# A change to a kernel

A Trainium2 kernel in raw Bass. Each change is traced through the code before it is run; then its result is given, and at the end why.

## The inputs

From the reference program:

~~~python
D_MODEL = 1024
BATCH = 1
SEQ = 1024
DEPTH = 2
HEAD_DIM = 64
A_HEADS = 4
A_QK = 2 * HEAD_DIM
A_V = 2 * HEAD_DIM
A_WIDTH = A_HEADS * A_V
B_HEADS = 8
B_DIM = HEAD_DIM
B_WIDTH = B_HEADS * B_DIM
DILATED_BRANCHES = ((128, 1), (512, 4), (2048, 16))
ATTN_BLOCK = 128
EVEN_IN = 2 * A_HEADS * A_QK + A_WIDTH + 3 * B_WIDTH
C_HEADS = 4
C_DK = D_MODEL // 2 // C_HEADS
C_DV = D_MODEL // C_HEADS
C_GATE_RANK = 16
C_TAU = 16.0
C_CHUNK = 64
ODD_IN = 2 * C_HEADS * C_DK + 2 * C_HEADS * C_DV + C_GATE_RANK
FFN_HIDDEN = -(-8 * D_MODEL // (3 * 256)) * 256
N_EVEN = (DEPTH + 1) // 2
N_ODD = DEPTH // 2
EPS = 1e-6
kernel_name = "hybrid_diffattn_dilated_gla_block"
f32 = jnp.float32
_drawn_inputs = setup_inputs
def setup_inputs(seed: int = 0) -> dict:
    key = jax.random.key(seed)
    ks = jax.random.split(key, 20)
    def w(k, shape, fan_in, gain=1.0):
        return jax.random.normal(k, shape, f32) * (gain * fan_in ** -0.5)
    return {
        "x": jax.random.normal(ks[0], (BATCH, SEQ, D_MODEL), f32),
        "c": jax.random.normal(ks[1], (BATCH, D_MODEL), f32),
        "ada_w": w(ks[2], (DEPTH, D_MODEL, 6 * D_MODEL), D_MODEL, 0.5),
        "ada_b": 0.01 * jax.random.normal(ks[3], (DEPTH, 6 * D_MODEL), f32),
        "norm_g": 1.0 + 0.02 * jax.random.normal(ks[4], (DEPTH, 4, D_MODEL), f32),
        "ev_w_in": w(ks[5], (N_EVEN, D_MODEL, EVEN_IN), D_MODEL),
        "ev_lambda": 0.1 * jax.random.normal(ks[6], (N_EVEN, 4, HEAD_DIM), f32),
        "ev_subln_g": 1.0 + 0.02 * jax.random.normal(ks[7], (N_EVEN, A_V), f32),
        "ev_w_out": w(ks[8], (N_EVEN, A_WIDTH + B_WIDTH, D_MODEL), A_WIDTH + B_WIDTH),
        "od_w_in": w(ks[9], (N_ODD, D_MODEL, ODD_IN), D_MODEL),
        "od_w_g2": w(ks[10], (N_ODD, C_GATE_RANK, C_HEADS * C_DK), C_GATE_RANK),
        "od_b_g2": 0.1 * jax.random.normal(ks[11], (N_ODD, C_HEADS * C_DK), f32),
        "od_head_g": 1.0 + 0.02 * jax.random.normal(ks[12], (N_ODD, C_DV), f32),
        "od_w_out": w(ks[13], (N_ODD, C_HEADS * C_DV, D_MODEL), C_HEADS * C_DV),
        "ffn_w_gate": w(ks[14], (DEPTH, D_MODEL, FFN_HIDDEN), D_MODEL),
        "ffn_w_up": w(ks[15], (DEPTH, D_MODEL, FFN_HIDDEN), D_MODEL),
        "ffn_w_down": w(ks[16], (DEPTH, FFN_HIDDEN, D_MODEL), FFN_HIDDEN),
    }
def setup_inputs(seed=0):
    import zlib
    import numpy as np
    out = dict(_drawn_inputs(seed))
    spreads = {}
    factors = {}
    for name, (base, spread) in spreads.items():
        noise = np.random.default_rng([zlib.crc32(name.encode()), seed]).standard_normal(out[name].shape)
        drawn = base * np.exp(spread * noise) if base else spread * noise
        out[name] = __import__('jax').numpy.asarray(drawn.astype(out[name].dtype))
    for name, factor in factors.items():
        out[name] = (out[name] * factor).astype(out[name].dtype)
    return out
~~~

## The kernel

This version passes the check below. Parts that the changes do not touch are left out, as marked.

~~~python
from contextlib import ExitStack
import math
import numpy as np
import concourse.bass as bass
from concourse import mybir
D = 1024
S = 1024
P = 128
KB = D // P
HALF = S // 2
A_HEADS, B_HEADS, HEAD_DIM = 4, 8, 64
C_HEADS, C_DK, C_DV, C_RANK, C_TAU = 4, 128, 256, 16, 16.0
# ... lines 13 to 36 left out
def trunk_kernel(nc, xT, cT, weights, ada_w, ada_bT, norm_gT, lam_p, subln_g, w_g2, b_g2, head_g,
# ... lines 38 to 41 left out
    with ctx:
        def sb(name, shape, dt=f32):
# ... lines 44 to 49 left out
        def here():
            return -(-nc.sbuf_base // 32) * 32
        at_x = here()
        x = sb("x", [P, KB, S])
        at_h = here()
# ... lines 55 to 61 left out
        at_ybuf = here()
        ybuf = sb("ybuf", [P, 8 * HALF])
        at_arena = here()
        arena = sb("arena", [P, 20736])
        glr = sb("glr", [P, S])
        rinv = sb("rinv", [P, 3, HALF])
        ident = sb("ident", [P, P])
        mean_w = sb("mean_w", [P, P])
        ones = sb("ones", [P, P])
        masks = sb("masks", [P, 8, P], u8)
        wg2 = sb("wg2", [P, P])
        bg2 = sb("bg2", [P, 1])
        cs = sb("cs", [P, KB])
        ada_b = sb("ada_b", [P, 96])
        mod = sb("mod", [P, 96])
        ng = sb("ng", [P, 64])
        gain = sb("gain", [P, 64])
        small = sb("small", [P, 128])
        ps = ctx.enter_context(nc.psum_tensor("ps", [P, 4096], f32))
        def bank(b, n=512):
            return ps[:, b * 512:b * 512 + n]
        y3 = ybuf[:, :].rearrange("p (k t) -> p k t", k=KB)
        yT = arena[:, 0:8192].rearrange("p (k t) -> p k t", k=KB)
        act = arena[:, 0:FB * HALF].rearrange("p (k t) -> p k t", k=FB)
        gate_buf = [arena[:, 11264:11776], arena[:, 19968:20480]]
        sq = arena[:, 11776:15872].rearrange("p (k t) -> p k t", k=KB)
        y_out1 = arena[:, 15872:19968].rearrange("p (k t) -> p k t", k=KB)
        ada_first = arena[:, 0:16384].rearrange("p (g u n) -> p g u n", g=2, u=KB)
        acc_first = arena[:, 16384:18432].rearrange("p (g n) -> p g n", g=2)
        lamv, mask_f = arena[:, 18432:18688], arena[:, 18688:19712]
        stage = arena[:, 0:1024].rearrange("p (s t) -> p s t", s=2)
        ada_raw = arena[:, 1024:3072].rearrange("p (s n) -> p s n", s=2)
        ada_acc = arena[:, 3072:6144].rearrange("p (g n) -> p g n", g=3)
        over = lambda name, cols, offset, dt: nc.alloc_sbuf_tensor_at(name, [P, cols], dt, offset=offset)
        h1_hi = over("h1_hi", 4096, at_arena, f32r)[:, :].rearrange("p (k t) -> p k t", k=KB)
        h1_lo = over("h1_lo", 4096, at_arena + 16384, f32r)[:, :].rearrange("p (k t) -> p k t", k=KB)
        hh, hl = [h_hi, h1_hi], [h_lo, h1_lo]
        sq1 = over("sq1", 4096, at_h, f32)[:, :].rearrange("p (k t) -> p k t", k=KB)
        pr_flat = over("pr_flat", 4096, at_x, f32)
        wt_flat = over("wt_flat", 4096, at_x + 16384, f32)
        qk_flat = [over("qk_flat0", 4096, at_arena + 32768, f32r), over("qk_flat1", 4096, at_ybuf, f32r)]
        q_high, q_low, k_high, k_low = ([t[:, 1024 * i:1024 * i + 1024] for t in qk_flat] for i in range(4))
        v_sb = arena[:, 12288:13312]
        v_tok = arena[:, 13312:14336].rearrange("p (n d) -> p n d", d=P)
        bias = arena[:, 14336:16384].rearrange("p (c k) -> p c k", c=2)
        dist = arena[:, 16384:17408]
        mask_bias = arena[:, 17408:18432]
        ada_two = arena[:, 18432:20480].rearrange("p (s n) -> p s n", s=2)
        junk = arena[:, 20480:20608]
        acc_one = rinv[:, 0:2, :].rearrange("p c t -> p (c t)")
        y_st_hi, y_st_lo = (t[:, :, :].rearrange("p c t -> p (c t)") for t in (a_hi, a_lo))
        keys = lambda t: t.rearrange("p (k q) -> p k q", q=P)
        wT = [[keys(wt_flat[:, 2048 * i + 1024 * c:2048 * i + 1024 * c + 1024]) for c in range(2)] for i in range(2)]
        pr = [pr_flat[:, t:t + 2048].rearrange("p (c k) -> p c k", c=2) for t in (0, 2048)]
        o_sb = glr[:, :].rearrange("p (n d) -> p n d", d=P)
        gq = arena[:, 8192:9216]
        gk = arena[:, 9216:10240]
        gvr = arena[:, 10240:12288].rearrange("p (b t) -> p b t", b=2)
        gb = arena[:, 12288:13312]
        gd = arena[:, 13312:14336]
        g_dif = [gd, ybuf[:, 2048:3072]]
        gx = arena[:, 14336:16384].rearrange("p (s t) -> p s t", s=2)
        attnT = arena[:, 16384:17408].rearrange("p (n i) -> p n i", i=P)
        qe = arena[:, 17408:18432]
        ke = arena[:, 18432:19456]
        ke_tok = arena[:, 19456:20480].rearrange("p (n d) -> p n d", d=P)
        state = arena[:, 20480:20736]
        gv_tok = ybuf[:, 0:2048].rearrange("p (n d) -> p n d", d=C_DV)
        go = ybuf[:, 2048:4096].rearrange("p (n d) -> p n d", d=C_DV)
        mx, nmx, rs = small[:, 0:16], small[:, 16:32], small[:, 32:48]
        r0, ms = small[:, 48:64], small[:, 64:72]
        coef, neglam = small[:, 72:73], small[:, 73:74]
        slope = small[:, 74:76]
        lam2 = small[:, 76:78]
        eps_c = small[:, 78:79]
        sub_g = small[:, 79:80]
        hg = small[:, 80:82]
        eblast = small[:, 82:90]
        unused = small[:, 90:91]
        s_const, s_x = sem("consts_loaded"), [sem("x_loaded0"), sem("x_loaded1")]
        ada_big = [sem(f"ada_first{i}") for i in range(4)]
        raw_full = [sem("raw_full0"), sem("raw_full1")]
        hi_done, lo_done = sem("w_hi_done"), sem("w_lo_done")
        unit_used = sem("unit_used")
        free0, free1 = sem("bank0_free"), sem("bank1_free")
        st_done = sem("proj_stored")
        ah_done, al_done = sem("a_hi_done"), sem("a_lo_done")
        dn_done, dn_ev0, dn_ev1 = sem("down_done"), sem("down_read_act"), sem("down_read_dve")
        xn_done, hh_done, hl_done = sem("xn_done"), sem("h_hi_done"), sem("h_lo_done")
        sq_done, ssum_done, mean_done = sem("square_done"), sem("square_summed"), sem("mean_done")
        root_done, rinv_done, x_upd = sem("root_done"), sem("rinv_done"), sem("x_updated")
        ada_full = [sem("ada_full0"), sem("ada_full1")]
        ada_used, acc_done, ada_mm, mod_done = sem("ada_used"), sem("ada_summed"), sem("ada_mm"), sem("mod_done")
# ... lines 155 to 161 left out
        s_read = [sem("scores_read0"), sem("scores_read1")]
# ... lines 163 to 232 left out
        def _(sp):
            sp.sem_inc(st_done, 16)
            sp.dma_start(cs[:, :], cT).then_inc(s_const, 16)
            sp.dma_start(ada_b[:, :], ada_bT).then_inc(s_const, 16)
            sp.dma_start(ng[:, :], norm_gT).then_inc(s_const, 16)
            sp.dma_start(ident[:, :], identity).then_inc(s_const, 16)
# ... lines 239 to 293 left out
            def attention():
                raw(0)
                raw(1)
                sp.wait_ge(mod_done, 1)
# ... lines 298 to 304 left out
                for b in range(HEADS):
# ... lines 306 to 319 left out
                    if b == 7:
                        sp.wait_ge(ch_done, 48)
                        sp.wait_ge(y_stored, 32 * 7)
                        for half in range(2):
                            t = slice(half * HALF, (half + 1) * HALF)
# ... lines 325 to 333 left out
                for half in range(2):
                    t = slice(half * HALF, (half + 1) * HALF)
                    sp.dma_start(x[:, :, t], x_in[:, :, t]).then_inc(x_again, 16)
            def gated():
                sp.wait_ge(st_done, 16 * 2 * PAIRS_IN + 16)
                sp.wait_ge(hl_done, 8 * (h_job(1, 0, 1) + 1))
                sp.wait_ge(mod_done, 9)
# ... lines 341 to 399 left out
        def _(pe):
            pe.sem_inc(unit_used, 2)
            pe.sem_inc(pv_done, 1)
            def unit(use, s, b, job=None, high=h_hi, low=h_lo, y_new=False, done=unit_used):
# ... lines 404 to 415 left out
                for k in range(KB):
                    mm = pe.matmul(bank(b), w_lo[:, s, k * P:(k + 1) * P], high[:, k, :], start=False, stop=k == KB - 1)
                mm.then_inc(done, 1)
# ... lines 419 to 440 left out
                            if layer == 0:
                                unit(use + 2 * i + s, (use + s) % 2, 2 * (i % 2) + s, None, hh[half], hl[half],
                                     y_new=half == i == s == 0)
                            else:
                                unit(use + 2 * i + s, (use + s) % 2, 2 * (i % 2) + s, job if i == s == 0 else None)
                            if post and (i, s) == (0, 1):
                                mean(*post[0])
                            if pre and (i, s) == (PAIRS_OUT - 1, 0):
                                mean(*pre)
                    return
                two_pairs(use, tiles, 0, job, {("in", 1, 0): 1, ("ffn", 0, 1): 0, ("ffn", 1, 1): 2}.get((phase, layer, half)))
                if post:
                    mean(*post[0])
                at = 1
                if pre:
                    two_pairs(use, tiles, 1, None)
                    two_pairs(use, tiles, 2, None)
                    mean(*pre)
                    at = 3
                with pe.Fori(at, n // 2) as i:
                    two_pairs(use, tiles, i, None)
            def mean(layer, kind, half):
                n = stat_job(layer, kind, half)
                if n < 2:
                    pe.wait_ge(sq_done, n + 1)
                    for k in range(KB):
                        mm = pe.matmul(bank((7, 5)[n]), mean_w[:, :], (y3, sq1)[n][:, k, :], start=k == 0, stop=k == KB - 1)
                    mm.then_inc(mean_done, 1)
                    return
                pe.wait_ge(ssum_done, n - 1)
                pe.wait_ge(root_done, n)
                pe.matmul(bank(7), mean_w[:, :], rinv[:, rinv_slot(kind, half), :], start=True, stop=True)\
                    .then_inc(mean_done, 1)
            def ada_turn(n, groups, acc=ada_acc):
                pe.wait_ge(acc_done, n + 1)
                if n:
                    pe.wait_ge(mod_done, n)
                for g in range(groups):
                    for m in range(KB):
# ... lines 480 to 485 stand in the diff
                    pe.wait_ge((ta_free, td_free)[lane], group)
                    for n in range(4):
                        m = 4 * lane + n
                        mm = pe.transpose(bank(4 + lane)[:, n * P:(n + 1) * P], v_sb[:, m * P:(m + 1) * P], ident[:, :])
                    mm.then_inc((ta_done, td_done)[lane], 1)
            def scores(n, b, slot):
                pe.wait_ge(s_read[0], 8 * b + n + 1)
                pe.wait_ge(s_read[1], 8 * b + n + 1)
                if n == 0:
                    pe.wait_ge(qk_lo, 4 * b + 4)
                W = 256 * ((n + 2) // 2)
                for k0 in range(0, W, 512):
                    w = min(512, W - k0)
                    for term, (q, k) in enumerate(((q_high, k_high), (q_low, k_high), (q_high, k_low))):
                        for c in range(2):
                            rows = slice(64 * c, 64 * c + 64)
                            mm = pe.matmul(ps[:, c * 1024 + k0:c * 1024 + k0 + w],
                                           q[slot][rows, n * P:(n + 1) * P], k[slot][rows, k0:k0 + w],
                                           start=term == 0, stop=term == 2)
                            if term == 2 and k0 + w == W:
                                mm.then_inc(s_done[c], 1)
            def attention_block(kind, b, slot, last=False):
                before = lambda t: events(b, t)
                def turn_weights(n, part=0):
                    count = [lane_count(kind, n, lane) + part for lane in range(2)]
                    if kind == 0:
                        pe.wait_ge(w_done, 8 * b + n + 1 + 1)
                    for c, lane, k0, m in lanes(kind, n):
                        if kind == 1 and k0 != 4 * part:
                            continue
                        if kind == 1:
                            pe.wait_ge(exp_done, 16 * b + 2 * n + c + 1 + 1)
                        pe.wait_ge((ta_free, td_free)[lane], before(count[lane]) + 1)
                        for i in range(m):
                            mm = pe.transpose(bank(4 + lane)[:, i * P:(i + 1) * P],
                                              pr[n % 2][:, c, (k0 + i) * P:(k0 + i + 1) * P], ident[:, :])
                        mm.then_inc((ta_done, td_done)[lane], 1)
                        count[lane] += 1
                def weigh(n):
# ... lines 525 to 532 stand in the diff
                                           v_tok[:, kb, :], start=kb == 0, stop=kb == n)
                    mm.then_inc(pv_done, 1)
                def turn_out():
                    if kind == 0:
                        pe.wait_ge(o_ready, b + 1)
                    else:
                        pe.wait_ge(o_done, 8 * b + 8 + 1)
                    for lane in range(2):
                        pe.wait_ge((ta_free, td_free)[lane], before(LANE[kind] + (not last)))
                        for n in range(4):
                            mm = pe.transpose(bank(4 + lane)[:, n * P:(n + 1) * P], o_sb[:, 4 * lane + n, :], ident[:, :])
                        mm.then_inc((ta_done, td_done)[lane], 1)
                scores(1, b, slot)
                for n in range(8):
                    if kind == 1:
# ... lines 548 to 553 stand in the diff
                        turn_weights(n)
                        if n:
                            weigh(n - 1)
                    elif n > 3:
                        turn_weights(n, 1)
                    if n < 6 and not last:
                        chunk(6 * (b + 1) + n)
                        if (b, n) == (6, 5):
                            pe.drain().then_inc(unit_used, 24)
                weigh(7)
                if not last:
                    turn_v(b + 1, before(LANE[kind]))
                    scores(0, b + 1, 1 - slot)
                turn_out()
            def attention():
                for c in range(6):
                    chunk(c)
                turn_v(0, 1)
                scores(0, 0, 0)
# ... lines 573 to 579 stand in the diff
                pe.wait_ge(free0, T_OUT[1] + 1)
                pe.wait_ge(free1, T_OUT[1] + 1)
                pe.wait_ge(glr_done, 2)
                pe.wait_ge(mod_done, 9)
                with pe.Fori(0, C_HEADS) as h:
                    pe.wait_ge(g_w, 32 * h + 32)
                    pe.wait_ge(g_yt, 4 * h + 1)
                    for n in range(2):
                        mm = pe.matmul(bank(n), wg2[:, :], glr[:, n * 512:(n + 1) * 512], start=True, stop=True)
                    mm.then_inc(g_z, 1)
                    pe.wait_ge(g_v, 16 * h + 16)
                    pe.wait_ge(g_or, 8 * h + 1)
                    pe.wait_ge(g_st, 8 * h + 1)
                    for n in range(4):
                        for i in range(2):
                            for b in range(2):
                                m = 2 * n + i
                                mm = pe.transpose(bank(4 + n)[:, i * 256 + b * P:i * 256 + (b + 1) * P],
                                                  gvr[:, b, m * P:(m + 1) * P], ident[:, :])
                        mm.then_inc(g_vt, 1)
                    pe.wait_ge(g_zread, 2 * h + 2)
                    for j in range(LEVELS + 1):
                        pe.wait_ge(g_x, 8 * h + j + 1)
                        pe.wait_ge(g_pred, 16 * h + 2 * max(0, j - 1) + 1)
                        for n in range(8):
                            t = slice(n * P, (n + 1) * P)
                            a, b = (gx[:, (j - 1) % 2, t], gx[:, (j - 1) % 2, t]) if j else (gk[:, t], gq[:, t])
                            mm = pe.matmul(bank(2 * (j % 2) + n // 4)[:, (n % 4) * P:(n % 4 + 1) * P], a, b,
                                           start=True, stop=True)
                        mm.then_inc(g_s, 1)
                        if j == 1:
                            pe.wait_ge(g_qk_done, 2 * h + 2)
                            for n in range(2):
                                pe.wait_ge(g_vtr, 4 * h + 4)
                                for i in range(4):
                                    m = 4 * n + i
                                    mm = pe.transpose(bank(4 + n)[:, i * P:(i + 1) * P], ke[:, m * P:(m + 1) * P], ident[:, :])
                                mm.then_inc(g_kt, 1)
                    pe.wait_ge(g_pred, 16 * h + 16 + 1)
                    pe.wait_ge(g_ktr, 2 * h + 2)
                    for n in range(8):
                        t = slice(n * P, (n + 1) * P)
# ... lines 622 to 628 left out
                        mm = pe.matmul(bank(4 + n % 2)[:, 0:C_DV], attnT[:, n, :], gv_tok[:, n, :], start=True, stop=n == 0)
                        if n:
                            pe.wait_ge(g_st, 8 * h + n + 1)
                            mm = pe.matmul(bank(4 + n % 2)[:, 0:C_DV], qe[:, t], state, start=False, stop=True)
                        mm.then_inc(g_o, 1)
                    for b in range(2):
                        for n in range(2):
                            pe.wait_ge(g_on, 2 * h + n + 1)
                            for i in range(4):
                                mm = pe.transpose(bank(2 * b + n)[:, i * P:(i + 1) * P],
                                                  go[:, 4 * n + i, b * P:(b + 1) * P], ident[:, :])
                            mm.then_inc(g_ot, 1)
                pe.wait_ge(g_yt, 4 * C_HEADS + 1)
            def down(layer, half):
# ... lines 643 to 647 left out
                def row(i, s, first, last):
                    u = use + 2 * i + s
                    slot = (use + s) % 2
                    cols = [slice(m * P, (m + 1) * P) for m in range(KB)]
                    pe.wait_ge(hi_done, u + 1)
                    pe.wait_ge(ah_done, FB * d + 2 * i + s + 1)
                    for m in range(KB):
                        pe.matmul(bank(m), w_hi[:, slot, cols[m]], a_hi[:, s, :], start=first, stop=False)
# ... lines 656 to 659 left out
                    for m in range(KB):
                        mm = pe.matmul(bank(m), w_lo[:, slot, cols[m]], a_hi[:, s, :], start=False, stop=last)
                    mm.then_inc(unit_used, 1)
# ... lines 663 to 673 left out
            ada_turn(0, 2, acc_first)
            for layer in range(2):
                if layer == 0:
                    attention()
                else:
                    for half in range(2):
# ... lines 680 to 684 left out
                        pe.matmul(bank(4)[:, 0:1], ident[:, :], ones[:, 0:1], start=True, stop=True).then_inc(glr_mm, 1)
                        ada_turn(7 + half, [3, 1][half])
# ... lines 687 to 696 left out
        def _(a):
# ... lines 698 to 709 left out
            def evict(c):
                u, half = chunk_of(c)
                b, j = divmod(u, 3)
                t = slice(half * HALF, (half + 1) * HALF)
# ... lines 714 to 740 left out
            def write_h(k, src, first_unit, norm=None):
                if k == 0:
                    a.wait_ge(unit_used, first_unit + 2)
                if norm:
# ... lines 745 to 748 left out
                    a.activation(dst[:, k, :], y3[:, k, :], ACT.Identity, bias=mod[:, sh:sh + 1]).then_inc(hh_done, 1)
# ... lines 750 to 791 left out
            def attention():
# ... lines 793 to 797 left out
                def block_(kind, b, slot, last):
# ... lines 799 to 805 left out
                    def exps(n):
                        for c in range(2):
                            a.wait_ge(nm_done, 8 * b + n + 1)
                            K = P * (n + 1)
                            a.activation(pr[n % 2][:, c, 0:K], pr[n % 2][:, c, 0:K], ACT.Exp, bias=nmx[:, 2 * n + c:2 * n + c + 1],
                                         accum_out=rs[:, 2 * n + c:2 * n + c + 1]).then_inc(exp_done, 1)
                    def output(n):
                        a.drain()
                        a.wait_ge(pv_done, 8 * b + n + 1 + 1)
                        if kind == 0:
                            r = r0[:, 2 * n:2 * n + 1]
                            out = bank(6, P)
                            a.activation(junk, out, ACT.Square, scale=r, accum_out=ms[:, n:n + 1])
                            a.activation(o_sb[:, n, :], out, ACT.Copy, scale=r).then_inc(o_done, 1)
                        else:
                            a.wait_ge(w_done, 8 * b + n + 1 + 1)
                            for c in range(2):
                                op = a.activation(o_sb[:, n, 64 * c:64 * c + 64], bank(6)[:, 192 * c:192 * c + 64], ACT.Copy,
                                                  scale=r0[:, 2 * n + c:2 * n + c + 1])
# ... lines 825 to 853 left out
                    if kind == 0:
                        a.drain()
                        a.activation(ms, ms, ACT.Sqrt, bias=eps_c, scale=1.0 / P).then_inc(sub_root, 1)
# ... lines 857 to 860 left out
                    for half in range(2):
                        a.wait_ge((ta_done, td_done)[half], before(LANE[kind] + (not last)))
                        dst = hh[half][:, b, :] if last else y_st_hi[:, half * HALF:(half + 1) * HALF]
                        a.activation(dst, bank(4 + half), ACT.Copy if kind else ACT.Identity,
                                     **({} if kind else {"scale": sub_g})).then_inc(y_hi, 1)
# ... lines 866 to 868 left out
            def gated():
                with a.Fori(0, C_HEADS) as h:
# ... lines 871 to 873 left out
                    a.activation(gd, gd, ACT.Exp, scale=-1.0)
# ... lines 875 to 880 left out
                    for lv in range(LEVELS):
# ... lines 882 to 884 left out
                        a.activation(v[:, :, 0, :], v[:, :, 0, :], ACT.Exp, scale=-1.0 / C_TAU)
                        a.activation(v[:, :, 1, :], v[:, :, 1, :], ACT.Exp, scale=1.0 / C_TAU)
                        a.drain().then_inc(g_f, 1)
                        if lv == 0:
                            a.activation(qe, gb, ACT.Exp, scale=1.0 / C_TAU).then_inc(g_eb, 1)
                            a.activation(eblast, gb.rearrange("p (n t) -> p n t", t=P)[:, :, P - 1], ACT.Exp, scale=1.0 / C_TAU)\
                                .then_inc(g_eb, 1)
                            a.wait_ge(g_ekd, h + 1)
                            a.activation(ke, ke, ACT.Exp, scale=1.0 / C_TAU).then_inc(g_ek, 1)
# ... lines 894 to 901 left out
                    for n in range(8):
                        a.wait_ge(g_o, 8 * h + n + 1)
                        a.activation(gd[:, 0:C_DV], bank(4 + n % 2)[:, 0:C_DV], ACT.Square, accum_out=ms[:, n:n + 1])
                        a.activation(go[:, n, :], bank(4 + n % 2)[:, 0:C_DV], ACT.Copy).then_inc(g_or, 1)
                        a.drain()
                    a.activation(ms, ms, ACT.Sqrt, bias=eps_c, scale=1.0 / C_DV).then_inc(g_root, 1)
# ... lines 908 to 918 left out
            a.wait_ge(mod_done, 1)
# ... lines 920 to 1005 left out
        def _(v):
            for count in (free1, s_read[0], s_read[1], td_free, blk_done, w_done, g_st, g_yt, g_pred,
                          ada_used):
                v.sem_inc(count, 1)
            def sum_squares(layer, kind, half):
# ... lines 1011 to 1013 left out
                v.tensor_reduce(r, sq.rearrange("p k t -> p t k"), axis=AX.X, op=ALU.add).then_inc(ssum_done, 1)
# ... lines 1015 to 1019 left out
            def xn(layer, kind, half, k):
                g = 8 * (4 * layer + (0 if kind == 0 else 2)) + k
                v.scalar_tensor_tensor(y3[:, k, :], x[:, k, half * HALF:(half + 1) * HALF], gain[:, g:g + 1],
                                       rinv[:, half, :], ALU.mult, ALU.mult).then_inc(xn_done, 1)
            def h_low(layer, kind, half, k, src=None):
# ... lines 1025 to 1028 left out
                else:
                    sh = 48 * layer + (0 if kind == 0 else 24) + k
                    v.scalar_tensor_tensor(dst[:, k, :], y3[:, k, :], mod[:, sh:sh + 1], high[:, k, :].bitcast(f32),
                                           ALU.add, ALU.subtract).then_inc(hl_done, 1)
            def normed(layer, kind, half, first=0, last=KB):
                for k in range(first, last):
# ... lines 1035 to 1038 left out
            def scaled(y):
                v.tensor_tensor(y, y, bcast_k(rinv[:, 2, :]), ALU.mult)
            def update(layer, kind, half, y):
# ... lines 1042 to 1044 left out
                    v.wait_ge(x_again, 32)
                for k in range(KB):
                    xs = x[:, k, half * HALF:(half + 1) * HALF]
                    op = v.scalar_tensor_tensor(xs, y[:, k, :], gain[:, g + k:g + k + 1], xs, ALU.mult, ALU.add)
                    if (layer, kind, half) == (1, 3, 1):
                        op.then_inc(x_final, 1)
                v.drain().then_inc(x_upd, 1)
            def hooks(layer, phase, half):
                post, pre = hosted(layer, phase, half)
                at = {}
                def put(n, f, *args):
                    at.setdefault(n, []).append((f, args))
                out = phase == "out"
                if post:
                    put(-1, sum_squares, *post[0])
                    put(0 if out else 1, inverse, *post[0])
                    put(0 if out else 1, scaled, post[1])
                    put(1 if out else 2, update, *post[0], post[1])
                if pre:
                    put(2 if out else 3, sum_squares, *pre)
                    put(2 if out else 5, inverse, *pre)
                    if phase == "in":
                        put(6, normed, *pre)
                    if out:
                        put(2, normed, *pre, 0, 4)
                return at
            def run(at, n):
                for f, args in at.get(n, []):
                    f(*args)
            def bcast_k(row):
                return row.rearrange("p (u t) -> p u t", u=1).broadcast_to([P, KB, HALF])
            def ada_unit(g, k, s, pair):
                v.wait_ge(ada_full[s], 16 * (pair - 8) + 16)
                v.scalar_tensor_tensor(ada_acc_at(g), ada_raw[:, s, :], cs[:, k:k + 1], ada_acc_at(g),
                                       ALU.mult, ALU.add).then_inc(ada_used, 1)
                v.drain()
            def ada_acc_at(g):
                if isinstance(g, int):
                    return ada_acc[:, g, :]
                return ada_acc[:, bass.ds(g, 1), :].rearrange("p u n -> p (u n)")
# ... lines 1085 to 1091 stand in the diff
                    if g in (1, 2, 4, 5):
                        o = 8 * (4 * layer + {1: 0, 2: 1, 4: 2, 5: 3}[g])
                        v.scalar_tensor_tensor(gain[:, o:o + 8], mod[:, 8 * grp:8 * grp + 8], 1.0, ng[:, o:o + 8],
                                               ALU.add, ALU.mult)
                v.drain().then_inc(mod_done, 1)
            def project(half):
                base, tiles = in_base(1, half), T_IN[1] + PAIRS_IN * half
                st = PAIRS_IN * half
                ada0 = [32, 44][half]
                groups = [3, 1][half]
                v.memset(ada_acc[:, 0:groups, :], 0.0)
                v.drain()
                def tile(i, j):
                    v.wait_ge(unit_used, base + 2 * i + 4)
                    v.wait_ge(st_done, 16 * (st + i) + 16)
                    v.tensor_copy(stage[:, 1, :], bank(2 * j + 1)).then_inc(free1, 1)
                at = hooks(1, "in", half)
                def group(g):
                    for j in range(4):
                        for s in range(2):
                            ada_unit(g, 2 * j + s, s, ada0 + 4 * g + j)
                        tile(4 * g + j, j % 2)
                        if at:
                            run(at, 4 * g + j)
                run(at, -1)
                if at:
                    for g in range(groups):
                        group(g)
                else:
                    with v.Fori(0, groups) as g:
                        group(g)
                if groups < 3:
                    with v.Fori(2 * groups, PAIRS_IN // 2) as i:
                        for j in range(2):
                            tile(2 * i + j, j)
                v.drain().then_inc(acc_done, 1)
                columns(7 + half, ada0 // 4, groups)
            def evict(c):
                u, half = chunk_of(c)
                b, j = divmod(u, 3)
                t = slice(half * HALF, (half + 1) * HALF)
                high, lower = ((q_high, q_low), (k_high, k_low))[j]
                v.wait_ge(qk_hi, qk_count(c))
                v.tensor_tensor(lower[b % 2][:, t], bank(chunk_bank(c)), high[b % 2][:, t].bitcast(f32), ALU.subtract)\
                    .then_inc(qk_lo, 1)
# ... lines 1137 to 1142 stand in the diff
                        .then_inc(ada_used, 1)
                if e % 8 == 7:
                    v.drain().then_inc(acc_done, 1)
                else:
                    v.drain()
            def attention():
                def biases(kind):
                    for c in range(kind + 1):
                        v.scalar_tensor_tensor(bias[:, c, :], dist, slope[:, c:c + 1], mask_bias, ALU.mult, ALU.add)
                    v.drain()
                def copy_v(b, group):
                    v.wait_ge(pv_done, 8 * b + 1)
                    v.wait_ge(td_done, group)
                    v.tensor_copy(v_tok[:, 4:8, :], bank(5).rearrange("p (m q) -> p m q", q=P)).then_inc(td_free, 1)
                def block_(kind, b, last=False):
                    before = lambda t: events(b, t)
                    count = 1
                    def copy_d(dst, m):
                        nonlocal count
                        count += 1
                        v.wait_ge(td_done, before(count))
                        v.tensor_copy(dst, bank(5)[:, 0:m * P].rearrange("p (m q) -> p m q", q=P)).then_inc(td_free, 1)
                    def biased(n):
                        for c in range(2):
                            K = P * (n + 1)
                            col = 2 * n + c
                            v.wait_ge(s_done[c], 8 * b + n + 1)
                            if n > 1:
                                v.wait_ge(ta_done, before(lane_count(kind, n - 1, 0)))
                                v.wait_ge(td_done, before(lane_count(kind, n - 1, 1)))
                            v.sem_inc(waited, 1)
                            v.tensor_tensor_reduce(out=pr[n % 2][:, c, 0:K], in0=ps[:, c * 1024:c * 1024 + K],
                                                   in1=bias[:, c if kind else 0, 1024 - K:1024], scale=SCORE_SCALE,
                                                   scalar=-3.0e38, op0=ALU.add, op1=ALU.max,
                                                   accum_out=mx[:, col:col + 1]).then_inc(s_read[c], 1)
                        v.drain()
                        v.tensor_scalar(nmx[:, 2 * n:2 * n + 2], mx[:, 2 * n:2 * n + 2], -1.0, None, ALU.mult).then_inc(nm_done, 1)
                    biased(0)
                    def copies(n):
                        for c, lane, k0, m in lanes(kind, n):
                            if lane == 1:
                                if n > 1:
                                    v.wait_ge(pv_done, 8 * b + n)
                                copy_d(wT[n % 2][c][:, k0:k0 + m, :], m)
                    for n in range(8):
                        a0 = 2 * n
                        if n and kind == 1:
# ... lines 1190 to 1197 stand in the diff
                        if kind == 0:
                            v.reciprocal(r0[:, a0:a0 + 2], rs[:, a0:a0 + 2])
                            v.drain()
                            v.scalar_tensor_tensor(coef, r0[:, a0 + 1:a0 + 2], neglam, rs[:, a0:a0 + 1], ALU.mult, ALU.mult)
                            v.drain()
                            K = P * (n + 1)
                            p = pr[n % 2]
                            v.scalar_tensor_tensor(p[:, 0, 0:K], p[:, 1, 0:K], coef, p[:, 0, 0:K], ALU.mult, ALU.add)\
# ... lines 1206 to 1211 stand in the diff
                            ada_step(8 * b + n)
                    copies(7)
                    if b == 3:
                        v.wait_ge(tab_full, 48)
                        v.memset(slope[:, 0:1], 0.5)
                        v.memset(slope[:, 1:2], 0.25)
                    else:
                        v.tensor_scalar(slope, slope, 0.25, None, ALU.mult)
                    v.drain()
                    if not last:
                        biases((b + 1) // 4)
                    if kind == 0:
                        v.wait_ge(sub_root, b + 1)
                        v.reciprocal(ms, ms)
                        v.drain()
                        v.tensor_scalar(ms, ms, 1.0 - LAM_INIT, None, ALU.mult)
                        v.drain()
                        v.tensor_tensor(o_sb, o_sb, ms.rearrange("p (n u) -> p n u", u=1).broadcast_to([P, 8, P]), ALU.mult)
                    if kind == 0:
                        v.drain().then_inc(o_ready, 1)
                    if not last:
                        copy_v(b + 1, before(LANE[kind]))
                    for half in range(2):
                        v.wait_ge(y_hi, 2 * b + half + 1)
                        high, lower = ((hh[half][:, b, :], hl[half][:, b, :]) if last else
                                       (t[:, half * HALF:(half + 1) * HALF] for t in (y_st_hi, y_st_lo)))
                        if kind == 0:
                            v.scalar_tensor_tensor(lower, bank(4 + half), sub_g, high.bitcast(f32), ALU.mult, ALU.subtract)\
                                .then_inc((ta_free, td_free)[half], 1)
                        else:
                            v.tensor_tensor(lower, bank(4 + half), high.bitcast(f32), ALU.subtract)\
                                .then_inc((ta_free, td_free)[half], 1)
                    v.drain().then_inc(blk_done, 1)
                v.wait_ge(tab_full, 32)
                v.memset(slope, 0.25)
                v.drain()
                biases(0)
                copy_v(0, 1)
                for b in range(HEADS):
                    block_(b // 4, b, b == HEADS - 1)
            def gated():
# ... lines 1253 to 1256 left out
                with v.Fori(0, C_HEADS) as h:
                    v.wait_ge(g_w, 32 * h + 32)
                    v.wait_ge(g_zread, 2 * h + 1)
                    v.tensor_scalar(gb, ps[:, 0:1024], bg2[:, :], 0.0, ALU.add, ALU.min).then_inc(g_zread, 1)
                    v.wait_ge(g_qk, 32 * h + 32)
                    v.tensor_scalar(gq, gq, C_DK ** -0.5, None, ALU.mult)
# ... lines 1263 to 1266 left out
                    for n in range(8):
                        v.tensor_tensor_scan(gx[:, 0, n * P:(n + 1) * P], ones[:, :], gb[:, n * P:(n + 1) * P], 0.0, ALU.mult, ALU.add)
# ... lines 1269 to 1281 left out
                    for lv in range(LEVELS):
                        half4 = lambda t: t.rearrange("p (n u t) -> p n u t", u=2, t=64 >> lv)
                        v.wait_ge(g_f, 7 * h + lv + 1)
                        v.tensor_tensor(half4(gx[:, lv % 2, :])[:, :, 0, :], half4(g_dif[lv % 2])[:, :, 0, :], half4(gk)[:, :, 0, :], ALU.mult)
                        v.tensor_tensor(half4(gx[:, lv % 2, :])[:, :, 1, :], half4(g_dif[lv % 2])[:, :, 1, :], half4(gq)[:, :, 1, :], ALU.mult)
                        v.drain().then_inc(g_x, 1)
                        if lv == 0:
                            v.wait_ge(g_eb, 2 * h + 2)
                            v.tensor_tensor(qe, qe, gq, ALU.mult).then_inc(g_qk_done, 1)
                            v.wait_ge(g_ek, h + 1)
                            v.tensor_tensor(ke, ke, gk, ALU.mult).then_inc(g_qk_done, 1)
                        masked(lv)
                    masked(LEVELS)
                    for n in range(7):
# ... lines 1296 to 1298 left out
                        else:
# ... lines 1300 to 1302 left out
                            v.scalar_tensor_tensor(state, state, eblast[:, n:n + 1], bank(6 + n % 2)[:, 0:C_DV],
                                                   ALU.mult, ALU.add).then_inc(g_st, 1)
# ... lines 1305 to 1308 left out
                    for n in range(0, 8, 4):
                        v.tensor_tensor(go[:, n:n + 4, :], go[:, n:n + 4, :],
                                        ms[:, n:n + 4].rearrange("p (n u) -> p n u", u=1).broadcast_to([P, 4, C_DV]), ALU.mult)\
                            .then_inc(g_on, 1)
                    v.wait_ge(g_silu, h + 1)
                    for b in range(2):
                        for n in range(2):
                            v.wait_ge(g_ot, 4 * h + 2 * b + n + 1)
                            dst = yT[:, bass.ds(2 * h + b, 1), n * 512:(n + 1) * 512].rearrange("p u t -> p (u t)")
                            v.scalar_tensor_tensor(dst, bank(2 * b + n), hg[:, b:b + 1], gvr[:, b, n * 512:(n + 1) * 512],
                                                   ALU.mult, ALU.mult).then_inc(g_yt, 1)
            v.memset(mean_w[:, :], 1.0 / D)
            v.memset(ones[:, :], 1.0)
# ... lines 1322 to 1326 left out
            for i in range(2):
                v.tensor_tensor_reduce(out=junk[:, 64 * i:64 * i + 64], in0=lamv[:, 128 * i:128 * i + 64], in1=lamv[:, 128 * i + 64:128 * i + 128],
                                       scale=1.0, scalar=0.0, op0=ALU.mult, op1=ALU.add, accum_out=lam2[:, i:i + 1])
# ... lines 1330 to 1333 left out
            v.tensor_scalar(neglam, neglam, -LAM_INIT, None, ALU.add)
            v.drain().then_inc(lam_dot, 1)
            v.wait_ge(cs_done, 1)
            for g in range(2):
                for k in range(KB):
                    v.wait_ge(ada_big[2 * g + k // 4], 16)
                    if k == 0:
                        v.tensor_scalar(acc_first[:, g, :], ada_first[:, g, k, :], cs[:, k:k + 1], None, ALU.mult)
                    else:
                        v.scalar_tensor_tensor(acc_first[:, g, :], ada_first[:, g, k, :], cs[:, k:k + 1], acc_first[:, g, :],
                                               ALU.mult, ALU.add)
                    v.drain()
                inverse(0, 0, g)
            v.drain().then_inc(acc_done, 1)
            columns(0, 0, 2)
# ... lines 1349 to 1358 left out
            for layer in range(2):
# ... lines 1360 to 1380 left out
                for half in range(2):
                    base, tiles, d = ffn_base(layer, half), T_FFN[layer] + FB * half, dn_idx(layer, half)
                    def pair(i, j):
# ... lines 1384 to 1386 left out
                        v.tensor_tensor(dst, gate_buf[j], bank(2 * j + 1), ALU.mult).then_inc(free1, 1)
# ... lines 1388 to 1413 left out
def kernel(x, c, ada_w, ada_b, norm_g, ev_w_in, ev_lambda, ev_subln_g, ev_w_out, od_w_in, od_w_g2, od_b_g2,
# ... lines 1415 to 1418 left out
    x, c, ada_w, ada_b, norm_g = (np.asarray(t) for t in (x, c, ada_w, ada_b, norm_g))
# ... lines 1420 to 1446 left out
    arrays = {
        "xT": x[0].T, "cT": c[0].reshape(KB, P).T, "weights": pack,
        "ada_w": ada_w.reshape(2, KB, P, 6, D).transpose(0, 3, 1, 2, 4).reshape(96, P, D),
        "ada_bT": ada_b.reshape(96, P).T, "norm_gT": norm_g.reshape(64, P).T,
# ... lines 1451 to 1466 left out
~~~

## The check

Each version is built for the chip and then run in the instruction-level simulator with its race detector on. The run must end, and the outputs must be finite and agree with the reference within bounds. A version can fail by a data race, a semaphore race, a deadlock, NaN or inf, wrong values, a read of memory that it has not written, or a refusal by the build. The simulator fills memory that was never written with NaN and refuses most reads of bytes that still belong to an earlier tile.

## Change 1, to the kernel above

~~~diff
--- before.py
+++ after.py
@@ -480,6 +480,13 @@
                         mm = pe.matmul(bank(6)[:, g * 8 + m:g * 8 + m + 1], acc[:, g, m * P:(m + 1) * P],
                                        ones[:, 0:1], start=True, stop=True)
                 mm.then_inc(ada_mm, 1)
+            def ada_sum(b):
+                pe.wait_ge(acc_done, b + 2)
+                pe.wait_ge(s_read[0], 8 * b + 9)
+                pe.wait_ge(s_read[1], 8 * b + 9)
+                for i in range(2):
+                    mm = pe.matmul(bank(1 + 2 * i), ones[:, :], acc_one[:, i * 512:(i + 1) * 512], start=True, stop=True)
+                mm.then_inc(ada_mm, 1)
             def turn_v(b, group):
                 pe.wait_ge(v_out, 2 * b + 2)
                 for lane in range(2):
@@ -525,8 +532,6 @@
                     pe.wait_ge(ta_free, before(lane_count(kind, n + 1, 0)) + 1)
                     pe.wait_ge(td_free, before(lane_count(kind, n + 1, 1)) + 1)
                     pe.wait_ge(o_done, 8 * b + n + 1)
-                    if n == 0 and b:
-                        pe.wait_ge(mod_done, min(b, 6) + 1)
                     for c in range(1 if kind == 0 else 2):
                         for kb in range(n + 1):
                             mm = pe.matmul(bank(6)[:, c * P:(c + 1) * P], wT[n % 2][c][:, kb, :],
@@ -548,6 +553,8 @@
                         turn_weights(n)
                         if n:
                             weigh(n - 1)
+                    if n == 2 and b:
+                        pe.wait_ge(mod_done, min(b, 6) + 1)
                     if n < 6:
                         scores(n + 2, b, slot)
                     if kind == 0:
@@ -573,7 +580,7 @@
                 for b in range(HEADS):
                     attention_block(b // 4, b, b % 2, b == HEADS - 1)
                     if b < 6:
-                        ada_turn(b + 1, 1, acc_one.rearrange("p (g n) -> p g n", g=1))
+                        ada_sum(b)
                 pe.wait_ge(ta_free, 4 * sum(LANE) + 1)
                 pe.wait_ge(td_free, 4 * sum(LANE) + 1)
             def gated():
@@ -1085,7 +1092,17 @@
             def columns(n, first, groups):
                 v.wait_ge(ada_mm, n + 1)
                 w = 8 * groups
-                v.tensor_tensor(mod[:, 8 * first:8 * first + w], bank(6, w), ada_b[:, 8 * first:8 * first + w], ALU.add)
+                here = slice(8 * first, 8 * first + w)
+                if 0 < n < 7:
+                    for m in range(KB):
+                        rows = bank(1 + 2 * (m // 4))[:, (m % 4) * P:(m % 4 + 1) * P]
+                        v.tensor_tensor_reduce(out=rows, in0=rows, in1=ident[:, :],
+                                               scale=1.0, scalar=0.0, op0=ALU.mult, op1=ALU.add,
+                                               accum_out=mod[:, 8 * first + m:8 * first + m + 1])
+                    v.drain()
+                    v.tensor_tensor(mod[:, here], mod[:, here], ada_b[:, here], ALU.add)
+                else:
+                    v.tensor_tensor(mod[:, here], bank(6, w), ada_b[:, here], ALU.add)
                 v.drain()
                 for grp in range(first, first + groups):
                     layer, g = divmod(grp, 6)
@@ -1137,6 +1154,8 @@
             def ada_step(e):
                 v.wait_ge(ada_full[e % 2], 16 * (e // 2) + 16)
                 if e % 8 == 0:
+                    if e:
+                        v.wait_ge(ada_mm, e // 8 + 1)
                     v.tensor_scalar(acc_one, ada_two[:, e % 2, :], cs[:, 0:1], None, ALU.mult).then_inc(ada_used, 1)
                 else:
                     v.scalar_tensor_tensor(acc_one, ada_two[:, e % 2, :], cs[:, e % 8:e % 8 + 1], acc_one, ALU.mult, ALU.add)\
@@ -1190,8 +1209,6 @@
                             copies(n - 1)
                         if n < 7:
                             biased(n + 1)
-                        if n == 0 and 0 < b < 7:
-                            columns(b, b + 1, 1)
                         if n and kind == 0:
                             copies(n - 1)
                         v.wait_ge(exp_done, 16 * b + 2 * n + 2 + 1)
@@ -1206,6 +1223,8 @@
                                 .then_inc(w_done, 1)
                         else:
                             v.reciprocal(r0[:, a0:a0 + 2], rs[:, a0:a0 + 2]).then_inc(w_done, 1)
+                        if n == 1 and 0 < b < 7:
+                            columns(b, b + 1, 1)
                         if 0 < n < 5 and not last:
                             evict(6 * (b + 1) + n - 1)
                         if b < 6:
~~~

### Trace

1. Hunks in the diff's order.
 - PE `ada_sum(b)`: waits `acc_done`, `s_read[0/1]`; writes banks 1 and 3 from `ones` and `acc_one`; increments `ada_mm`.
 - `weigh`: drops the `mod_done` wait at n == 0.
 - `attention_block`: adds that wait at n == 2, ahead of `scores(4)`.
 - PE `attention`: `ada_turn(b + 1, ...)` becomes `ada_sum(b)`.
 - DVE `columns`: for n in 1..6 it reads banks 1 and 3 against `ident`, accumulating into `mod`; otherwise bank 6 as before.
 - `ada_step`: at e % 8 == 0 and e > 0, waits `ada_mm` at e // 8 + 1.
 - DVE block loop: `columns(b, b + 1, 1)` moves from n == 0 to n == 1, after `w_done`.

2. Arithmetic of the new sum. The old path gave `bank(6)[p, m]` = sum over k of `acc[k, m*128+p]`. The new matmul has stationary `ones` [128,128] and moving `acc_one[:, i*512:(i+1)*512]`, so every output partition of bank 1+2i holds the column sums of that half. In `columns`, m = 0 takes bank 1 columns 0..127, m = 3 bank 1 columns 384..511, m = 4 bank 3 columns 0..127, m = 7 bank 3 columns 384..511. Multiplying by `ident` and adding along the free axis leaves column m*128+p on partition p. It lands in `mod[:, 8*first+m]`, and `ada_b` is added afterwards. Same value, same place. `scalar=0.0` with `op1=ALU.add` seeds the sum with zero, as in the `lam2` reductions. The off-diagonal products are finite values times zero.

3. Legality. Each matmul output is 512 fp32, exactly one bank; a bank is 512 fp32 columns per the Trainium skill's PSUM page. The reduce has one PSUM input (`in0=rows`) and one SBUF input (`ident`), within the limit of one PSUM tensor input for VectorE; its PSUM output `rows` is fp32. In and out coincide element for element, not shifted. `accum_out` is a [128,1] column of `mod`. The name `here` is a local slice in `columns`; the function `here()` is used in the outer scope for offsets, so the shadowing stays local. `ones` and `ident` are both written before this: `ones` by the DVE memset ahead of the first `acc_done`, `ident` by the start-up DMA that earlier transposes already rely on.

4. Can `ada_sum(b)` overwrite scores still being read? Banks 1 and 3 hold keys 512..1023 for c = 0 and 1. `scores` opens with `pe.wait_ge(s_read[0], 8 * b + n + 1)`, and `s_read` starts at 1, one more per `biased`. After block b's eight reads the count is 8b+9, exactly the new wait. For b = 0 it is 9, after `biased(7)`; for b = 5, 49. A tenth increment, `biased(0)` of block b+1, reads only K = 128 columns of banks 0 and 2, so nothing in banks 1 and 3 is pending. Closed.

5. What does PE write before DVE has read the sums? After `ada_sum(b-1)` PE enters block b: `scores(1)` has W = 256*(3//2) = 256, banks 0 and 2. At n = 0 `scores(2)` has W = 512; at n = 1 `scores(3)` has W = 512; still banks 0 and 2. At n = 2 `scores(4)` has W = 768 and reaches banks 1 and 3. The new wait stands right before it: `if n == 2 and b: pe.wait_ge(mod_done, min(b, 6) + 1)`. `scores(0, b)` was issued before `ada_sum(b-1)` with W = 256, so it too misses these banks. Transposes use banks 4 and 5, `weigh` bank 6. `chunk_bank` is in left-out lines; but scores already write banks 0..3 with only `s_read` and `qk_lo` as printed guards, so nothing printed places a chunk there, and the verdict rests on the printed lines.

6. Counts of `mod_done`. `columns(0)` gives 1; `columns(b)` gives b+1 for b = 1..6. At b = 1 the wait is 2, from `columns(1)`; at b = 6 it is 7; at b = 7 it is min(7,6)+1 = 7, already met. `columns` drains before the increment, so the in-place writes to banks 1 and 3 are finished. This also keeps `ada_sum(b)` from overwriting unread sums of `ada_sum(b-1)`, replacing the `mod_done` wait inside `ada_turn`.

7. Counts of `ada_mm` and `acc_done`. The first `ada_turn(0, 2, acc_first)` makes `ada_mm` 1; `ada_sum(b)` makes it b+2. `columns(1)` waits 2, `columns(6)` waits 7 = `ada_sum(5)`. `acc_done` is 1 from the start, then one more at each e % 8 == 7, so b+2 after block b; the wait matches. The increment sits on the second matmul; matmuls complete in program order per the skill's TensorE page, so both banks are covered. Later `ada_turn(7, ...)` waits `acc_done` 8 and `mod_done` 7, unchanged. Each of the three semaphores has a single printed incrementing engine apart from start-up.

8. Reuse of `acc_one`. Since `columns` moved later than `ada_step(8b)`, is the overwrite still ordered behind PE's read? `ada_step(8)` waits `ada_mm` 2 = `ada_sum(0)`; `ada_step(24)` waits 4 = `ada_sum(2)`; `ada_step(40)` waits 6 = `ada_sum(4)`. After `ada_sum(5)`, `columns(6)` puts DVE behind the last read. The added wait closes it.

9. Deadlock of the DVE wait in `ada_step(8b)`. It waits for `ada_sum(b-1)`, which in PE order follows `turn_out` of block b-1 and precedes `scores(1, b)`. DVE has by then passed `o_ready`, `copy_v(b)` and the last evictions of block b-1. DVE has also passed `biased(1)` in this n = 0 trip, whose `s_done` comes from `scores(1, b)`, later on PE than `ada_sum(b-1)`. So the value is already there.

10. Deadlock of the PE wait at n = 2. DVE's n = 1 trip needs `scores(2)` and the turns of n = 0 for `biased(2)` and `copies(0)`, then `exp_done` for n = 1, fed by the earlier `biased(1)`. All sit at PE n = 0 or earlier. `w_done` for n = 1 is issued before `columns`, so `turn_weights(1)` at PE n = 1 is served. For kind 1, PE at n = 2 first runs `turn_weights(2)` and `weigh(1)`; these need `exp_done` for n = 2 and `copies(1)`, and DVE reaches `copies(1)` after `columns`, without needing `scores(4)`: its `biased(3)` uses `scores(3)`. `evict` now follows `columns` in the n = 1 trip, yet `columns` waits only for `ada_mm`, already met, so a PE chunk waiting on that eviction is merely later. No cycle.

11. The removed wait in `weigh`. It protected bank 6 while `columns(b)` read the sum there. For n = 1..6 neither `ada_sum` nor `columns` touches bank 6 now; its remaining readers are behind `o_done`, still waited on. Bank 6 returns to ada work only at `ada_turn(7)`, after attention.

12. Same-engine hazards in `columns`. The eight reduces write different columns of `mod` and different PSUM columns. A `v.drain()` separates them from the `ada_b` add, a second drain precedes the `gain` computation. The skill's warning that a VectorE read-after-write needs an explicit ordering is met by these drains. The range of `mod` written equals the old one.

13. Weighing. No fault was found. The riskiest access is the DVE read and in-place write of banks 1 and 3 in block b while PE runs on; it is closed by the n == 2 wait on `mod_done` before `scores(4)`, the first score tile to reach those banks. The remaining doubt is in the omitted `chunk` lines. The forecast is a pass.

Verdict before the run: it passes the check (chance of passing: 89 in 100).

### Result

The version passed the check. It also gave the right result on a Trainium2 chip.

## Why change 1 passed

A near version failed with a data race:

~~~text
RaceCondition: Single-core race (core 0)
WRITE(arena) without proper synchronization with prior op WRITE(arena) which is DVE instruction #183, but this WRITE is only synchronized with DVE instructions through #181.
Prior Instruction I-11797 : DVE TENSOR_TENSOR_REDUCE wait:S[ada_mm]>=2 out=[dt.float32@arena_set+20608:[[20736, 128], [1, 128]], dt.float32@mod_set+16:[[96, 128], [1, 1]]] in=[dt.float32@ps_set+512:[[4096, 128], [1, 128]], dt.float32@ident_set:[[128, 128], [1, 128]], 0, 1] isa_opcode=174 verify=True op_name=TENSOR_TENSOR_REDUCE rd1_en=True subdim=0 shape=CustomDveShape.TTSS imm2=0.0 row=1 perf_max=0 stateful=False 
[cut]
~~~

From that version to this one:

~~~diff
--- before.py
+++ after.py
@@ -109,5 +109,4 @@
         ada_two = arena[:, 18432:20480].rearrange("p (s n) -> p s n", s=2)
         junk = arena[:, 20480:20608]
-        diag_out = arena[:, 20608:20736]
         acc_one = rinv[:, 0:2, :].rearrange("p c t -> p (c t)")
         y_st_hi, y_st_lo = (t[:, :, :].rearrange("p c t -> p (c t)") for t in (a_hi, a_lo))
@@ -1097,5 +1096,6 @@
                 if 0 < n < 7:
                     for m in range(KB):
-                        v.tensor_tensor_reduce(out=diag_out, in0=bank(1 + 2 * (m // 4))[:, (m % 4) * P:(m % 4 + 1) * P], in1=ident[:, :],
+                        rows = bank(1 + 2 * (m // 4))[:, (m % 4) * P:(m % 4 + 1) * P]
+                        v.tensor_tensor_reduce(out=rows, in0=rows, in1=ident[:, :],
                                                scale=1.0, scalar=0.0, op0=ALU.mult, op1=ALU.add,
                                                accum_out=mod[:, 8 * first + m:8 * first + m + 1])
~~~

The fragile place is the discarded full-width output of the eight reductions in `columns`. They follow one another with no `v.drain()` until the loop ends, so their outputs must not share bytes.

In the passing version `rows = bank(1 + 2 * (m // 4))[:, (m % 4) * P:(m % 4 + 1) * P]` serves as both `out` and `in0`. Over m = 0..7 this names eight disjoint 128-column pieces of banks 1 and 3, and each accumulator goes to its own column of `mod`.

The near version wrote every `out` to `diag_out`, `arena[:, 20608:20736]`. Its message reports a write to `arena` not synchronized with an earlier write by DVE instruction #183, a `TENSOR_TENSOR_REDUCE` after `ada_mm>=2` with `out` at `arena_set+20608`, reading `ps_set+512` (bank 1, m = 0) and writing `mod_set+16`. That is m = 0 of `columns(1, 2, 1)`. The second write is not named; likely it is the m = 1 reduction.

The deciding rule, from the message: two writes by VectorE to the same bytes need synchronization, and queue order does not supply it. Overwriting PSUM is harmless because the next matmul into those columns has `start=True`, and `scores(4)` waits on `mod_done` after the final drain.

The trace in hindsight. The forecast was right. Step 12 decided it: "The eight reduces write different columns of `mod` and different PSUM columns"; recounted, m = 0..7 give eight disjoint pieces. Step 13 ranked another access riskiest, banks 1 and 3 against PE; that ordering holds too, but it is not what the near version broke.

Step 11 holds. For n = 0 the wait in `weigh` is `8 * b + 1`, and for kind 1 `turn_out` waits for `8 * b + 8 + 1` after the eight outputs of a block, so the count starts at one and the wait stands for all `8 * b` earlier outputs. The first write of bank 6 in block b is behind those reads, and the old sum reader has left the bank.

Steps 5 and 13 rested on left-out `chunk` lines; the pass settles that doubt for the simulator, and the chip run gave the right result.

To carry over. When a loop of VectorE reductions keeps only the accumulator, check that the discarded full-width outputs are disjoint, or that a wait or an explicit drain separates them.
